# A change to a kernel

A Trainium2 kernel in raw Bass. Each change is traced through the code before it is run; then its result is given, and at the end why.

## The inputs

From the reference program:

~~~python
D_MODEL = 1024
BATCH = 1
SEQ = 256
DEPTH = 2
GROUP_HEADS = 4
HEAD_DIM = 64
GROUP_WIDTH = GROUP_HEADS * HEAD_DIM
N_GROUPS = 4
D_MIX = N_GROUPS * GROUP_WIDTH
BLOCK = 128
RET_CHUNK = 128
MLA_Q_RANK = 256
MLA_KV_RANK = 128
MLA_NOPE = 64
MLA_ROPE = 32
MLA_V = 64
ROPE_BASE = 10000.0
FORGET_BIAS_INIT = 4.0
PEER_HEADS = 8
PEER_KEYS = 128
PEER_EXPERTS = PEER_KEYS * PEER_KEYS
PEER_HALF = 128
PEER_QDIM = 2 * PEER_HALF
PEER_TOPK = 16
PEER_CHUNK = 128
EPS = 1e-6
IN_SPLITS = (GROUP_WIDTH,) * 4 + (GROUP_WIDTH,) * 3 + (GROUP_HEADS,) + (GROUP_WIDTH,) * 3 + (MLA_Q_RANK, MLA_KV_RANK, MLA_ROPE)
D_IN = sum(IN_SPLITS)
kernel_name = 'hybrid_ret_fox_sb_mla_peer'
_drawn_inputs = setup_inputs
def setup_inputs(seed: int = 0) -> dict:
    key = jax.random.key(seed)
    ks = jax.random.split(key, 16)
    f32 = jnp.float32
    def normal(k, shape, scale):
        return jax.random.normal(k, shape, f32) * scale
    def gain(k, shape):
        return 1.0 + 0.02 * jax.random.normal(k, shape, f32)
    return {
        'x': normal(ks[0], (BATCH, SEQ, D_MODEL), 1.0),
        'norm_mix': gain(ks[1], (DEPTH, D_MODEL)),
        'w_in': normal(ks[2], (DEPTH, D_MODEL, D_IN), D_MODEL ** -0.5),
        'b_forget': FORGET_BIAS_INIT + 0.5 * jax.random.normal(ks[3], (DEPTH, GROUP_HEADS), f32),
        'norm_cq': gain(ks[4], (DEPTH, MLA_Q_RANK)),
        'norm_ckv': gain(ks[5], (DEPTH, MLA_KV_RANK)),
        'w_uq': normal(ks[6], (DEPTH, MLA_Q_RANK, GROUP_HEADS * (MLA_NOPE + MLA_ROPE)), MLA_Q_RANK ** -0.5),
        'w_ukv': normal(ks[7], (DEPTH, MLA_KV_RANK, GROUP_HEADS * (MLA_NOPE + MLA_V)), MLA_KV_RANK ** -0.5),
        'head_gain': gain(ks[8], (DEPTH, D_MIX)),
        'w_out': normal(ks[9], (DEPTH, D_MIX, D_MODEL), D_MIX ** -0.5),
        'norm_ffn': gain(ks[10], (DEPTH, D_MODEL)),
        'w_query': normal(ks[11], (DEPTH, D_MODEL, PEER_HEADS * PEER_QDIM), D_MODEL ** -0.5),
        'sub_keys': normal(ks[12], (DEPTH, PEER_HEADS, 2, PEER_KEYS, PEER_HALF), PEER_HALF ** -0.5),
        'expert_u': normal(ks[13], (DEPTH, PEER_EXPERTS, D_MODEL), D_MODEL ** -0.5),
        'expert_v': normal(ks[14], (DEPTH, PEER_EXPERTS, D_MODEL), PEER_HEADS ** -0.5),
        'norm_final': gain(ks[15], (D_MODEL,)),
    }
def setup_inputs(seed=0):
    import zlib
    import numpy as np
    out = dict(_drawn_inputs(seed))
    spreads = {}
    factors = {'norm_cq': 3.09, 'norm_final': 2.886}
    for name, (base, spread) in spreads.items():
        noise = np.random.default_rng([zlib.crc32(name.encode()), seed]).standard_normal(out[name].shape)
        drawn = base * np.exp(spread * noise) if base else spread * noise
        out[name] = __import__('jax').numpy.asarray(drawn.astype(out[name].dtype))
    for name, factor in factors.items():
        out[name] = (out[name] * factor).astype(out[name].dtype)
    return out
~~~

## The kernel

This version passes the check below. Parts that the changes do not touch are left out, as marked.

~~~python
from contextlib import ExitStack
import numpy as np
import concourse.bass as bass
from concourse import mybir
F32 = mybir.dt.float32
F32R = mybir.dt.float32r
U32 = mybir.dt.uint32
ACT = mybir.ActivationFunctionType
ALU = mybir.AluOpType
AX_X = mybir.AxisListType.X
P = 128
D_MODEL = 1024
SEQ = 256
# ... lines 14 to 21 left out
PEER_HEADS = 8
PEER_KEYS = 128
TOPK = 16
EPS = 1e-6
ROPE_BASE = 10000.0
SCALE = HEAD_DIM ** -0.5
SCALE_MLA = MLA_QK ** -0.5
T = SEQ // P
# ... lines 30 to 35 stand in the diff
PAIRS = CHUNKS // 2
BLK = 3 * P
# ... lines 38 to 44 stand in the diff
    i = np.arange(P, dtype=np.float32)
    k, q = i[:, None], i[None, :]
    tri_ge = (k >= q).astype(np.float32)
# ... lines 48 to 76 left out
def hybrid_ret_fox_sb_mla_peer(nc, x, stream, gains, small, mixer_consts, fixed_consts, gain_final, out):
    with ExitStack() as ctx:
        def sb(name, shape, dt=F32):
            return ctx.enter_context(nc.sbuf_tensor(name, shape, dt))
        class Count:
            def __init__(self, name, per, first=0):
                self.sem, self.per, self.first = ctx.enter_context(nc.semaphore(name)), per, first
            def at(self, l, n):
                return l * self.per + (self.first + n)
        raw = sb("raw", [P, 4, CHUNK])
# ... lines 87 to 93 stand in the diff
        picked = sb("picked", [P, 3, T, PEER_HEADS * TOPK])
        ss = sb("ss", [P, 2, T])
        css = sb("css", [P, 2, 2, T])
        hss = sb("hss", [P, 2, 32])
        gs = sb("gs", [P, 2, T, PEER_HEADS])
# ... lines 99 to 106 stand in the diff
        rank_f = sb("rank_f", [P, 2, TOPK])
        match = sb("match", [P, 2, TOPK * TOPK])
        with nc.sbuf_tensor("act_head", [P, KT, SEQ], F32R) as act_head, \
# ... lines 110 to 120 stand in the diff
            assert used[0] <= E_TILES * SEQ, used[0]
            return arena[:, used[0] - n:used[0]]
        xn = carve(T * D_MODEL).rearrange("p (t d) -> p t d", t=T)
        wt = [carve(HEADS * BLK).rearrange("p (h n) -> p h n", h=HEADS) for _ in range(4)]
        consts = carve(MIXER_CONST_COLS)
        at, c = 0, {}
# ... lines 127 to 137 left out
        fs_t = carve(8 * SEQ).rearrange("p (j s) -> p j s", s=SEQ)
# ... lines 139 to 159 left out
        kd_t = ret_t
        ya = arena[:, c_at:c_at + 4 * T * GROUP_WIDTH].rearrange("p (g n) -> p g n", g=4)
        ysq = fs_t.rearrange("p j s -> p (j s)").rearrange("p (g n) -> p g n", g=4)
# ... lines 163 to 169 stand in the diff
        work = [ctx.enter_context(nc.psum_tensor(f"work{i}", [P, 512], F32)) for i in range(4)]
        raw_in = [Count(f"raw_in{i}", 16 * PAIRS // 2) for i in range(2)]
        head_in = Count("head_in", CHUNKS)
        rest_in = Count("rest_in", CHUNKS, 2)
# ... lines 174 to 180 stand in the diff
        x_ready = Count("x_ready", 1, 1)
        x_mid = Count("x_mid", 1)
        std_ready = Count("std_ready", 2)
# ... lines 184 to 226 left out
        hss_ready = Count("hss_ready", 1)
        hstd_ready = Count("hstd_ready", 1)
        score_out = Count("score_out", 8)
# ... lines 230 to 240 stand in the diff
        w_head_in = Count("w_head_in", E_TILES)
        w_rest_in = Count("w_rest_in", E_TILES, 2)
        out_done = Count("out_done", 0)
        act_step = Count("act_step", ACT_STEPS)
        dve_step = Count("dve_step", DVE_STEPS)
        route_step = Count("route_step", UNITS * ROUTE_STEPS)
# ... lines 247 to 254 left out
        def after_register_wait(eng):
            eng.sem_inc(passed, 1)
        block = ctx.enter_context(nc.Block())
        @block.sync
        def _(sp):
# ... lines 260 to 263 left out
            with sp.Fori(1, DEPTH * PAIRS // 2) as k:
                for slot in range(2):
                    sp.wait_ge(rest_in.sem, 4 * k + (2 * slot + rest_in.first - 2))
# ... lines 267 to 270 left out
        def _(pool):
            pool.dma_start(fixed[:], fixed_consts).then_inc(fixed_in.sem, 16)
            pool.dma_start(xs[:], x).then_inc(x_in.sem, 16)
            with pool.Fori(0, DEPTH) as l:
# ... lines 275 to 279 left out
            pool.dma_start(arena[:, 0:D_MODEL], gain_final.to_broadcast([P, D_MODEL])).then_inc(fixed_in.sem, 16)
        @block.tensor
        def _(pe):
            mm = nc.tensor.matmul
# ... lines 284 to 306 stand in the diff
                        mm(acc[2 * t + n][:], a_head(t), head[:, s, n * 512:(n + 1) * 512], start=first, stop=False)
                for t in range(T):
# ... lines 309 to 314 stand in the diff
                        ins = mm(acc[2 * t + n][:], a_head(t), rest[:, s, n * 512:(n + 1) * 512], start=False, stop=last)
                ins.then_inc(chunk_done.sem, 1)
            def wide(l, c0):
                for kt in range(KT):
                    wide_chunk(l, c0 + kt, kt % 2, lambda t: act_head[:, kt, t * P:(t + 1) * P],
                               lambda t: act_rest[:, kt, t * P:(t + 1) * P], kt == 0, kt == KT - 1)
            def turn(l, use):
                pe.wait_ge(xn_ready.sem, xn_ready.at(l, use + 1))
                for kt in range(KT):
                    for t in range(T):
                        ins = pe.transpose(work[kt // 2][:, (kt % 2) * SEQ + t * P:(kt % 2) * SEQ + (t + 1) * P],
                                           xn[:, t, kt * P:(kt + 1) * P], ident)
                    if kt % 2:
                        ins.then_inc(turned.sem, 1)
                pe.wait_ge(act_rest_in.sem, act_rest_in.at(l, 4 * use + 4))
            def keys_by_queries(o, k_t, q_t):
                mm(o[:, 0:SEQ], k_t[:, 0:P], q_t, start=True, stop=True)
                return mm(o[:, SEQ:BLK], k_t[:, P:SEQ], q_t[:, P:SEQ], start=True, stop=True)
            def weighted(g, w, v):
                for h in range(HEADS):
                    o = acc[g][:, h * HEAD_DIM:(h + 1) * HEAD_DIM]
                    mm(o, w[:, h, 0:P], v(0, h), start=True, stop=True)
                    o = acc[g][:, GROUP_WIDTH + h * HEAD_DIM:GROUP_WIDTH + (h + 1) * HEAD_DIM]
                    mm(o, w[:, h, P:SEQ], v(0, h), start=True, stop=False)
                    ins = mm(o, w[:, h, SEQ:BLK], v(1, h), start=False, stop=True)
                ins.then_inc(o_out.sem, 1)
            def rows(h):
                return slice((h % 2) * HEAD_DIM, (h % 2 + 1) * HEAD_DIM)
            with pe.Fori(0, DEPTH) as l:
                pe.wait_ge(x_ready.sem, x_ready.at(l, 0))
# ... lines 345 to 350 stand in the diff
                pe.wait_ge(bank_free.sem, bank_free.at(l, 4))
                for j in range(4):
                    for t in range(T):
                        ins = pe.transpose(work[j // 2][:, (j % 2) * SEQ + t * P:(j % 2) * SEQ + (t + 1) * P],
# ... lines 355 to 357 left out
                for h in range(HEADS):
                    keys_by_queries(work[h], ret_t[rows(h), 2 + h // 2, :], ret_t[rows(h), h // 2, :])\
# ... lines 360 to 375 left out
                mm(acc[0][:, HEADS:2 * HEADS], c["ones"], lf[:, 0, 0, :], start=False, stop=True).then_inc(fcum_out.sem, 1)
# ... lines 377 to 393 left out
                for h in range(HEADS):
                    mm(work[h][:, 0:BLK], c["tri_ge"], za[:, h, :], start=True, stop=False)
                    mm(work[h][:, P:SEQ], c["ones"], za[:, h, SEQ:BLK], start=False, stop=True).then_inc(cum_out.sem, 1)
# ... lines 397 to 413 left out
                def turn_weights(base):
                    for h in range(HEADS):
                        pe.wait_ge(soft_exp.sem, soft_exp.at(l, base + h + 1))
                        for j in range(3):
                            ins = pe.transpose(work[h][:, j * P:(j + 1) * P], soft[:, h, j * P:(j + 1) * P], ident)
# ... lines 419 to 424 left out
                for h in range(HEADS):
                    pe.wait_ge(soft_t_ready.sem, soft_t_ready.at(l, h + 1))
                    mm(work[h][:, 0:P], qd_t[0:MLA_QK, h, 0:P], kd_t[0:MLA_QK, h, 0:P], start=True, stop=True)
                    mm(work[h][:, P:BLK], qd_t[0:MLA_QK, h, P:SEQ], kd_t[0:MLA_QK, h, :], start=True, stop=True)\
# ... lines 429 to 432 left out
                weighted(3, wt[3], lambda t, h: mla_v[:, t, h, :])
                turn(l, 1)
# ... lines 435 to 442 stand in the diff
                        if t:
                            pe.wait_ge(score_in.sem, score_in.at(l, m4 + 1))
                        for m in range(4):
                            ins = mm(work[m4][:, m * P:(m + 1) * P], query_t[:, 4 * m4 + m, t * P:(t + 1) * P],
                                     keys_t[:, 4 * m4 + m, :], start=True, stop=True)
# ... lines 448 to 483 stand in the diff
                act.wait_ge(rest_in.sem, rest_in.at(l, cj - 1))
                nc.scalar.copy(head[:, slot, :], raw[:, raw_slot, :]).then_inc(head_in.sem, 1)
            def ahead(l, c0, n, j0=0):
                for j in range(j0, j0 + n):
                    split_head(l, c0 + (j + 2), j % 2, (j + 2) % 4)
# ... lines 489 to 493 left out
            def act_heads(l, use, g0):
                for b in range(4):
                    act.wait_ge(turned.sem, turned.at(l, 4 * use + b + 1))
                    for kt in (2 * b, 2 * b + 1):
                        ins = nc.scalar.activation(act_head[:, kt, :], work[b][:, (kt % 2) * SEQ:(kt % 2 + 1) * SEQ],
                                                   ACT.Copy, scale=gain[:, g0 + kt:g0 + kt + 1])
# ... lines 500 to 508 left out
            def weights_t(l, base, dst):
                for h in range(HEADS):
                    act.wait_ge(soft_turned.sem, soft_turned.at(l, base + h + 1))
                    nc.scalar.copy(dst[:, h, :], work[h][:, 0:BLK]).then_inc(soft_t_ready.sem, 1)
            eps = EPS
            with act.Fori(0, DEPTH) as l:
# ... lines 515 to 521 left out
                ahead(l, C_WIDE1, 8)
                act.wait_ge(chunk_done.sem, chunk_done.at(l, C_TALL))
                for t in range(T):
                    nc.scalar.copy(rv[:, t, :], acc[2 * t + 1][:, 0:GROUP_WIDTH])
                for t in range(T):
                    ins = nc.scalar.activation(rg[:, t, :], acc[2 * t + 1][:, GROUP_WIDTH:512], ACT.Silu)
                ins.then_inc(rv_ready.sem, 1)
# ... lines 529 to 535 stand in the diff
                for b in range(2):
                    ins = nc.scalar.copy(ret_t[:, 2 * b:2 * b + 2, :], work[b][:].rearrange("p (j s) -> p j s", s=SEQ))
                ins.then_inc(ret_t_ready.sem, 1)
                act.wait_ge(chunk_done.sem, chunk_done.at(l, C_OUT))
                for n in range(2):
                    ins = nc.scalar.copy(g2[:, 0, n * 512:(n + 1) * 512], acc[n][:])
# ... lines 542 to 544 left out
                for a, (c0, n) in enumerate(((CQ, MLA_Q_RANK), (CKV, MLA_KV_RANK))):
                    for t in range(T):
                        step(nc.scalar.activation(scratch[:, 0:n], g2[:, t, c0:c0 + n], ACT.Square,
# ... lines 548 to 551 left out
                for h in range(HEADS):
                    act.wait_ge(sc_out.sem, sc_out.at(l, h + 1))
                    nc.scalar.activation(zs[:, h, :], work[h][:, 0:BLK], ACT.Copy, scale=SCALE).then_inc(zs_ready.sem, 1)
# ... lines 555 to 577 left out
                for a, dst in enumerate((qd_t, kd_t)):
                    for b in range(2):
                        ins = nc.scalar.copy(dst[0:MLA_QK, 2 * b:2 * b + 2, :],
# ... lines 581 to 591 left out
                act_heads(l, 1, G_HEAD)
                ahead(l, C_OUT, 8)
# ... lines 594 to 604 stand in the diff
                        act.wait_ge(score_out.sem, score_out.at(l, 4 * t + m4 + 1))
# ... lines 606 to 635 stand in the diff
            act.wait_ge(x_ready.sem, DEPTH + 1)
            for t in range(T):
                nc.scalar.activation(arena[:, (2 + t) * D_MODEL:(3 + t) * D_MODEL], xs[:, t, :], ACT.Square,
                                     accum_out=ss[:, 0, t:t + 1]).then_inc(act_step.sem, 1)
            act.wait_ge(act_step.sem, DEPTH * ACT_STEPS + 2)
# ... lines 641 to 646 left out
        def _(dve):
            tt, ts = nc.vector.tensor_tensor, nc.vector.tensor_scalar
            dve.sem_inc(rest_in.sem, 2)
            dve.sem_inc(unit_done.sem, 1)
            dve.sem_inc(gate_used.sem, 2)
            dve.sem_inc(w_rest_in.sem, 2)
            dve.wait_ge(x_in.sem, 16)
            dve.sem_inc(x_ready.sem, 1)
            def split_rest(l, cj, slot, raw_slot):
                dve.wait_ge(head_in.sem, head_in.at(l, cj + 1))
                dve.wait_ge(chunk_done.sem, chunk_done.at(l, cj - 1))
                tt(rest[:, slot, :], raw[:, raw_slot, :], head[:, slot, :].bitcast(F32), ALU.subtract)\
# ... lines 659 to 665 stand in the diff
                for t in range(T):
                    ins = ts(xn[:, t, :], xs[:, t, :], ss[:, 1, t:t + 1], None, ALU.mult)
                ins.then_inc(xn_ready.sem, 1)
            def act_rests(l, use, g0):
                for b in range(4):
                    dve.wait_ge(act_head_in.sem, act_head_in.at(l, 4 * use + b + 1))
                    for kt in (2 * b, 2 * b + 1):
                        ins = nc.vector.scalar_tensor_tensor(
                            out=act_rest[:, kt, :], in0=work[b][:, (kt % 2) * SEQ:(kt % 2 + 1) * SEQ],
                            scalar=gain[:, g0 + kt:g0 + kt + 1], in1=act_head[:, kt, :].bitcast(F32),
                            op0=ALU.mult, op1=ALU.subtract)
                    ins.then_inc(act_rest_in.sem, 1)
            def rope(dst, src, table, heads, half, tmp, step):
                n = 2 * half
# ... lines 680 to 682 left out
                tt(a, src, cos[:, None, :].to_broadcast([P, heads, n]), ALU.mult)
                tt(b[:, :, 0:half], src[:, :, half:n], sin[:, None, 0:half].to_broadcast([P, heads, half]), ALU.mult)
                step(tt(b[:, :, half:n], src[:, :, 0:half], sin[:, None, half:n].to_broadcast([P, heads, half]), ALU.mult))
                ins = tt(dst, a, b, ALU.add)
# ... lines 687 to 690 left out
            def weights_max(l, base, n, scale, step):
                for h in range(HEADS):
# ... lines 693 to 695 left out
                    step(tt(soft[:, h, :], work[h][:, 0:BLK], c["causal"], ALU.add))
                    nc.vector.reduce_max(mx[:, 2 * n, 0, h:h + 1], soft[:, h, 0:P], AX_X)
                    step(nc.vector.reduce_max(mx[:, 2 * n, 1, h:h + 1], soft[:, h, P:BLK], AX_X))
                    ts(mx[:, 2 * n + 1, :, h], mx[:, 2 * n, :, h], -scale, None, ALU.mult).then_inc(soft_max.sem, 1)
# ... lines 700 to 707 stand in the diff
                dve.wait_ge(small_in.sem, small_in.at(l, 48))
                for t in range(T):
                    ahead(l, C_TALL, 2, 2 * t)
# ... lines 711 to 716 left out
                ahead(l, C_TALL, 4, 4)
                ahead(l, C_WIDE2, 8)
                dve.wait_ge(chunk_done.sem, chunk_done.at(l, C_OUT))
# ... lines 720 to 724 left out
                tt(lf[:, 0, :, :], g2[:, :, FF:FF + HEADS],
                   gain[:, None, G_BF:G_BF + HEADS].to_broadcast([P, T, HEADS]), ALU.add).then_inc(ff_ready.sem, 1)
# ... lines 727 to 733 left out
                for h in range(HEADS):
                    dve.wait_ge(sa_out.sem, sa_out.at(l, h + 1))
                    tt(wt[0][:, h, :], work[h][:, 0:BLK], decay[:, h, :], ALU.mult).then_inc(wa_ready.sem, 1)
# ... lines 737 to 743 left out
                nc.vector.scalar_tensor_tensor(out=lf[:, 0, :, :], in0=lf[:, 0, :, :], scalar=0.0, in1=lf[:, 1, :, :],
                                               op0=ALU.min, op1=ALU.subtract).then_inc(ls_ready.sem, 1)
# ... lines 746 to 749 left out
                ts(fc[:, :, 8 + HEADS:16], cum, -1.0 / SCALE, None, ALU.mult).then_inc(fc_ready.sem, 1)
# ... lines 751 to 759 left out
                tt(za[:, :, :], za[:, :, :], strict, ALU.mult).then_inc(sp_ready.sem, 1)
# ... lines 761 to 769 left out
                for h in range(HEADS):
                    dve.wait_ge(cum_out.sem, cum_out.at(l, h + 1))
                    tt(zs[:, h, :], zs[:, h, :], work[h][:, 0:BLK], ALU.subtract).then_inc(logw_ready.sem, 1)
                weights_max(l, 0, 0, SCALE, step)
                dve.wait_ge(ew_ready.sem, ew_ready.at(l, 1))
                tt(wt[2][:, :, :], za[:, :, :], strict, ALU.mult).then_inc(wc_ready.sem, 1)
# ... lines 776 to 797 left out
                for g in range(4):
                    ins = tt(xn[:, :, g * GROUP_WIDTH:(g + 1) * GROUP_WIDTH].rearrange("p t (h d) -> p t h d", d=HEAD_DIM),
                             ya[:, g, :].rearrange("p (t h d) -> p t h d", t=T, d=HEAD_DIM),
                             hss[:, 1, 8 * g:8 * g + 8].rearrange("p (t h) -> p t h", t=T)[:, :, :, None]
                             .to_broadcast([P, T, HEADS, HEAD_DIM]), ALU.mult)
                step(ins)
                tt(xn[:, :, 0:GROUP_WIDTH], xn[:, :, 0:GROUP_WIDTH], rg[:, :, :], ALU.mult).then_inc(xn_ready.sem, 1)
                act_rests(l, 1, G_HEAD)
                ahead(l, C_OUT, 8)
                def add_residual(done):
                    dve.wait_ge(chunk_done.sem, chunk_done.at(l, done))
                    for t in range(T):
                        for n in range(2):
                            x_part = xs[:, t, n * 512:(n + 1) * 512]
                            ins = tt(x_part, x_part, acc[2 * t + n][:], ALU.add)
                    return ins
                add_residual(C_QUERY).then_inc(x_mid.sem, 1)
# ... lines 815 to 919 stand in the diff
            nc.vector.reciprocal(ss[:, 1, :], ss[:, 1, :]).then_inc(dve_step.sem, 1)
            dve.wait_ge(dve_step.sem, DEPTH * DVE_STEPS + 1)
            dve.wait_ge(fixed_in.sem, 32)
            for t in range(T):
                ins = nc.vector.scalar_tensor_tensor(out=xs[:, t, :], in0=xs[:, t, :], scalar=ss[:, 1, t:t + 1],
                                                     in1=arena[:, 0:D_MODEL], op0=ALU.mult, op1=ALU.mult)
            ins.then_inc(rot_ready.sem, 1)
def stream_layout(w_in, w_out, w_query, expert_u, expert_v):
# ... lines 928 to 933 left out
    def tall(m):
        return m.reshape(KT, P, -1, P).transpose(2, 1, 0, 3).reshape(-1, P, CHUNK)
    second = np.concatenate([fv, sv, cq, ckv, kr, ff], 1)
    second = np.pad(second, ((0, 0), (0, D_MODEL - second.shape[1])))
# ... lines 938 to 975 left out
~~~

## The check

Each version is built for the chip and then run in the instruction-level simulator with its race detector on. The run must end, and the outputs must be finite and agree with the reference within bounds. A version can fail by a data race, a semaphore race, a deadlock, NaN or inf, wrong values, a read of memory that it has not written, or a refusal by the build. The simulator fills memory that was never written with NaN and refuses most reads of bytes that still belong to an earlier tile. The race detector takes semaphore waits and drains, with what follows from them, as order. Queue order serves between TensorE's matmuls and transposes, except in the row-tile case below; on another engine it does not order a compute instruction's write after an earlier compute instruction's read, whatever the distance. It also counts as data races, when nothing orders them, two engines on one PSUM bank and 32-partition quadrant, reads included; two matmuls from different row tiles of one tiling mode into one bank and quadrant; and two Pool instructions in which different Q7 cores both read or both write the same 16 partitions, the cores being counted from each operand's start partition. A wait on an engine's compute instruction covers its earlier compute instructions. Most reads of SBUF or PSUM bytes last written under another tensor's name are refused, padding included.

## Change 1, to the kernel above

~~~diff
--- before.py
+++ after.py
@@ -30,6 +30,7 @@
 KT = D_MODEL // P
 CHUNK = KT * P
 E_TILES = PEER_KEYS
+HALF = E_TILES // 2
 C_WIDE1, C_TALL, C_WIDE2, C_OUT, C_QUERY, C_U = 0, 8, 16, 24, 32, 48
 C_V = C_U + E_TILES
 CHUNKS = C_V + E_TILES
@@ -38,7 +39,7 @@
 FV, SV, CQ, CKV, KR, FF = 0, 256, 512, 768, 896, 928
 NEG_BIG = -1e30
 NEG_OUT = -3.0e38
-ACT_STEPS, DVE_STEPS, ROUTE_STEPS = 12, 43, 19
+ACT_STEPS, DVE_STEPS, ROUTE_STEPS = 12, 41, 16
 G_MIX, G_HEAD, G_FFN, G_CQ, G_CKV, G_BF, GAINS = 0, 8, 16, 24, 26, 27, 31
 W_UQ, W_UKV, W_KEYS, SMALL = 0, 768, 1280, 1280 + 16 * PEER_KEYS
 def constants():
@@ -87,7 +88,7 @@
         head = sb("head", [P, 2, CHUNK], F32R)
         rest = sb("rest", [P, 2, CHUNK], F32R)
         xs = sb("xs", [P, T, D_MODEL])
-        arena = sb("arena", [P, (E_TILES + 1) * SEQ])
+        arena = sb("arena", [P, E_TILES * SEQ])
         gain = sb("gain", [P, GAINS])
         fixed = sb("fixed", [P, 2 * P])
         ident, iota = fixed[:, 0:P], fixed[:, P:2 * P]
@@ -99,8 +100,9 @@
         top_v = sb("top_v", [P, 2, TOPK])
         top_i = sb("top_i", [P, 2, TOPK], U32)
         top_f = sb("top_f", [P, 2, TOPK])
-        left = sb("left", [P, TOPK * TOPK])
+        left = sb("left", [P, 2, P])
         cand = sb("cand", [P, TOPK * TOPK])
+        stage = sb("stage", [P, 2, P])
         best_v = sb("best_v", [P, TOPK])
         best_i = sb("best_i", [P, TOPK], U32)
         rank_i = sb("rank_i", [P, 2, TOPK], U32)
@@ -110,11 +112,10 @@
                 nc.sbuf_tensor("act_rest", [P, KT, SEQ], F32R) as act_rest:
             pass
         picked_t = sb("picked_t", [P, 3, SEQ])
-        hot1 = sb("hot1", [P, 8, P])
-        hot2 = sb("hot2", [P, 8, P])
+        hot1 = sb("hot1", [P, 2, 4, HALF])
+        hot2 = sb("hot2", [P, 2, 4, P])
         w_head = sb("w_head", [P, 2, SEQ], F32R)
         w_rest = sb("w_rest", [P, 2, SEQ], F32R)
-        sb("rest_of_act", [P, 256])
         used = [0]
         def carve(n):
             used[0] += n
@@ -163,7 +164,7 @@
         query_t = arena[:, T * D_MODEL:T * D_MODEL + 16 * SEQ].rearrange("p (m s) -> p m s", s=SEQ)
         assert 16 * SEQ <= 4 * HEADS * BLK
         acts = arena[:, 0:E_TILES * SEQ].rearrange("p (i s) -> p i s", s=SEQ)
-        SCORE_SLOT = E_TILES + 1 - T * PEER_HEADS
+        SCORE_SLOT = E_TILES - T * PEER_HEADS
         def scores(unit):
             return arena[:, bass.ds((unit + SCORE_SLOT) * SEQ, SEQ)]
         acc = [ctx.enter_context(nc.psum_tensor(f"acc{i}", [P, 512], F32)) for i in range(4)]
@@ -174,7 +175,7 @@
         head_free = Count("head_free", CHUNKS, 2)
         chunk_done = Count("chunk_done", CHUNKS, 2)
         TALLS = 4 + 8 + E_TILES // 2
-        bank_free = Count("bank_free", TALLS, 4)
+        bank_free = Count("bank_free", TALLS, 2)
         fixed_in = Count("fixed_in", 0)
         x_in = Count("x_in", 0)
         small_in = Count("small_in", 48)
@@ -230,11 +231,12 @@
         score_in = Count("score_in", 8)
         UNITS = T * PEER_HEADS
         unit_done = Count("unit_done", UNITS, 1)
-        gate_ready = Count("gate_ready", 1)
         gate_exp = Count("gate_exp", 1)
         gates_done = Count("gates_done", 1)
         picked_turned = Count("picked_turned", 1)
-        GROUPS = SEQ // 4
+        picked_t_in = Count("picked_t_in", 1)
+        staged = Count("staged", UNITS)
+        GROUPS = 2 * SEQ // 4
         hot_ready = Count("hot_ready", GROUPS)
         gate_out = Count("gate_out", GROUPS)
         gate_used = Count("gate_used", GROUPS, 2)
@@ -284,23 +286,33 @@
             pe.sem_inc(head_free.sem, 2)
             pe.sem_inc(chunk_done.sem, 2)
             pe.wait_ge(fixed_in.sem, 16)
-            def tall_block(l, c0, use0):
-                for j in range(8):
+            def tall_block(l, c0, pair0, between=None):
+                for j in range(4):
                     s, bank = j % 2, work[j // 2]
                     o = bank[:, (j % 2) * SEQ:(j % 2 + 1) * SEQ]
                     if j % 2 == 0:
-                        pe.wait_ge(bank_free.sem, bank_free.at(l, use0 + (j // 2 - 3)))
+                        pe.wait_ge(bank_free.sem, bank_free.at(l, pair0 + (j // 2 - 1)))
                     pe.wait_ge(head_in.sem, head_in.at(l, c0 + (j + 1)))
                     for kt in range(KT):
                         w = head[:, s, kt * P:(kt + 1) * P]
                         mm(o, w, act_head[:, kt, :], start=(kt == 0), stop=False)
                         ins = mm(o, w, act_rest[:, kt, :], start=False, stop=False)
                     ins.then_inc(head_free.sem, 1)
+                    if between:
+                        between(j)
                     pe.wait_ge(rest_in.sem, rest_in.at(l, c0 + (j + 1)))
                     for kt in range(KT):
-                        ins = mm(o, rest[:, s, kt * P:(kt + 1) * P], act_head[:, kt, :], start=False, stop=(kt == KT - 1))
+                        ins = mm(o, rest[:, s, kt * P:(kt + 1) * P], act_head[:, kt, :],
+                                 start=False, stop=(kt == KT - 1))
                     ins.then_inc(chunk_done.sem, 1)
-            def wide_chunk(l, cj, s, a_head, a_rest, first, last):
+            def gates_of(l, n, b):
+                pe.wait_ge(hot_ready.sem, hot_ready.at(l, n + 1))
+                pe.wait_ge(gate_used.sem, gate_used.at(l, n - 1))
+                for q in range(4):
+                    ins = mm(work[2 + b][:, q * HALF:(q + 1) * HALF], hot2[:, b, q, :], hot1[:, b, q, :],
+                             start=True, stop=True)
+                ins.then_inc(gate_out.sem, 1)
+            def wide_chunk(l, cj, s, a_head, a_rest, first, last, between=None):
                 pe.wait_ge(head_in.sem, head_in.at(l, cj + 1))
                 for t in range(T):
                     for n in range(2):
@@ -309,6 +321,8 @@
                     for n in range(2):
                         ins = mm(acc[2 * t + n][:], a_rest(t), head[:, s, n * 512:(n + 1) * 512], start=False, stop=False)
                 ins.then_inc(head_free.sem, 1)
+                if between:
+                    between()
                 pe.wait_ge(rest_in.sem, rest_in.at(l, cj + 1))
                 for t in range(T):
                     for n in range(2):
@@ -345,6 +359,7 @@
                 turn(l, 0)
                 wide(l, C_WIDE1)
                 tall_block(l, C_TALL, 0)
+                tall_block(l, C_TALL + 4, 2)
                 pe.wait_ge(rot_ready.sem, rot_ready.at(l, 1))
                 pe.wait_ge(rv_ready.sem, rv_ready.at(l, 1))
                 wide(l, C_WIDE2)
@@ -435,8 +450,8 @@
                 wide(l, C_OUT)
                 turn(l, 2)
                 after_register_wait(pe)
-                with pe.Fori(0, 2) as half:
-                    tall_block(l, C_QUERY + half * 8, 4 + half * 4)
+                with pe.Fori(0, 4) as k:
+                    tall_block(l, C_QUERY + k * 4, 4 + k * 2)
                 pe.wait_ge(bank_free.sem, bank_free.at(l, 4 + 8))
                 for t in range(T):
                     for m4 in range(4):
@@ -448,36 +463,35 @@
                         ins.then_inc(score_out.sem, 1)
                 pe.wait_ge(score_in.sem, score_in.at(l, 8))
                 after_register_wait(pe)
-                with pe.Fori(0, E_TILES // 8) as u:
-                    tall_block(l, C_U + u * 8, 12 + u * 4)
-                pe.wait_ge(bank_free.sem, bank_free.at(l, TALLS))
+                with pe.Fori(0, UNITS) as u:
+                    tall_block(l, C_U + u * 4, 12 + u * 2)
                 pe.wait_ge(gates_done.sem, gates_done.at(l, 1))
                 for a in range(3):
                     for t in range(T):
-                        ins = pe.transpose(work[a // 2][:, (a % 2) * SEQ + t * P:(a % 2) * SEQ + (t + 1) * P],
+                        ins = pe.transpose(work[2 + a // 2][:, (a % 2) * SEQ + t * P:(a % 2) * SEQ + (t + 1) * P],
                                            picked[:, a, t, :], ident)
                 ins.then_inc(picked_turned.sem, 1)
-                with pe.Fori(0, GROUPS // 2) as g:
-                    for b in range(2):
-                        pe.wait_ge(hot_ready.sem, hot_ready.at(l, 2 * g + (b + 1)))
-                        pe.wait_ge(gate_used.sem, gate_used.at(l, 2 * g + (b - 1)))
-                        for q in range(4):
-                            ins = mm(work[2 + b][:, q * P:(q + 1) * P], hot2[:, 4 * b + q, :], hot1[:, 4 * b + q, :],
-                                     start=True, stop=True)
-                        ins.then_inc(gate_out.sem, 1)
-                def v_block(i0, first, last):
+                pe.wait_ge(picked_t_in.sem, picked_t_in.at(l, 1))
+                after_register_wait(pe)
+                with pe.Fori(0, HALF // 4) as u:
+                    tall_block(l, C_U + HALF + u * 4, 12 + HALF // 2 + u * 2,
+                               lambda j: gates_of(l, 4 * u + j, j % 2))
+                def v_block(i0, first, last, with_gates):
                     for j in range(4):
                         pe.wait_ge(w_head_in.sem, w_head_in.at(l, i0 + (j + 1)))
                         pe.wait_ge(w_rest_in.sem, w_rest_in.at(l, i0 + (j + 1)))
                         wide_chunk(l, C_V + i0 + j, j % 2, lambda t: w_head[:, j % 2, t * P:(t + 1) * P],
-                                   lambda t: w_rest[:, j % 2, t * P:(t + 1) * P], first and j == 0, last and j == 3)
-                v_block(0, True, False)
-                with pe.Fori(1, E_TILES // 4 - 1) as v:
-                    v_block(4 * v, False, False)
-                v_block(E_TILES - 4, False, True)
+                                   lambda t: w_rest[:, j % 2, t * P:(t + 1) * P], first and j == 0, last and j == 3,
+                                   (lambda: gates_of(l, GROUPS // 2 + i0 + j, j % 2)) if with_gates else None)
+                v_block(0, True, False, True)
+                with pe.Fori(1, HALF // 4) as v:
+                    v_block(4 * v, False, False, True)
+                with pe.Fori(HALF // 4, E_TILES // 4 - 1) as v:
+                    v_block(4 * v, False, False, False)
+                v_block(E_TILES - 4, False, True, False)
         @block.scalar
         def _(act):
-            act.sem_inc(bank_free.sem, 4)
+            act.sem_inc(bank_free.sem, 2)
             def split_head(l, cj, slot, raw_slot):
                 act.wait_ge(raw_in[raw_slot // 2].sem, raw_in[raw_slot // 2].at(l, 4 * (cj + (4 - raw_slot))))
                 act.wait_ge(head_free.sem, head_free.at(l, cj - 1))
@@ -529,7 +543,7 @@
                 for b in range(4):
                     ahead(l, C_TALL, 2, 2 * b)
                     act.wait_ge(chunk_done.sem, chunk_done.at(l, C_TALL + 2 * b + 2))
-                    nc.scalar.copy(fs_t[:, 2 * b:2 * b + 2, :], work[b][:].rearrange("p (j s) -> p j s", s=SEQ))\
+                    nc.scalar.copy(fs_t[:, 2 * b:2 * b + 2, :], work[b % 2][:].rearrange("p (j s) -> p j s", s=SEQ))\
                         .then_inc(bank_free.sem, 1)
                 ahead(l, C_WIDE2, 8)
                 act.wait_ge(ret_turned.sem, ret_turned.at(l, 1))
@@ -594,11 +608,11 @@
                 act.wait_ge(x_mid.sem, x_mid.at(l, 1))
                 std(l, 1, step)
                 act_heads(l, 2, G_FFN)
-                with act.Fori(0, 2) as half:
-                    for b in range(4):
-                        ahead(l, C_QUERY + half * 8, 2, 2 * b)
-                        act.wait_ge(chunk_done.sem, chunk_done.at(l, C_QUERY + half * 8 + (2 * b + 2)))
-                        nc.scalar.copy(query_t[:, bass.ds(half * 8 + 2 * b, 2), :],
+                with act.Fori(0, 4) as k:
+                    for b in range(2):
+                        ahead(l, C_QUERY + k * 4, 2, 2 * b)
+                        act.wait_ge(chunk_done.sem, chunk_done.at(l, C_QUERY + k * 4 + (2 * b + 2)))
+                        nc.scalar.copy(query_t[:, bass.ds(k * 4 + 2 * b, 2), :],
                                        work[b][:].rearrange("p (j s) -> p j s", s=SEQ)).then_inc(bank_free.sem, 1)
                 for t in range(T):
                     for m4 in range(4):
@@ -606,30 +620,41 @@
                         at = (SCORE_SLOT + t * PEER_HEADS + 2 * m4) * SEQ
                         nc.scalar.copy(arena[:, at:at + 512], work[m4][:]).then_inc(score_in.sem, 1)
                 nc.scalar.preload_act_table(ACT.Gelu)
-                with act.Fori(0, E_TILES // 8) as u:
-                    act.wait_ge(unit_done.sem, unit_done.at(l, u))
-                    for b in range(4):
-                        ahead(l, C_U + u * 8, 2, 2 * b)
-                        act.wait_ge(chunk_done.sem, chunk_done.at(l, C_U + u * 8 + (2 * b + 2)))
-                        nc.scalar.activation(acts[:, bass.ds(u * 8 + 2 * b, 2), :],
+                def activations(i0):
+                    for b in range(2):
+                        ahead(l, C_U + i0, 2, 2 * b)
+                        act.wait_ge(chunk_done.sem, chunk_done.at(l, C_U + i0 + (2 * b + 2)))
+                        nc.scalar.activation(acts[:, bass.ds(i0 + 2 * b, 2), :],
                                              work[b][:].rearrange("p (j s) -> p j s", s=SEQ), ACT.Gelu)\
                             .then_inc(bank_free.sem, 1)
-                act.wait_ge(gate_ready.sem, gate_ready.at(l, 1))
+                with act.Fori(0, UNITS) as u:
+                    act.wait_ge(unit_done.sem, unit_done.at(l, u))
+                    nc.scalar.copy(stage[:, :, :], scores(u).rearrange("p (a n) -> p a n", a=2)).then_inc(staged.sem, 1)
+                    activations(u * 4)
+                act.wait_ge(unit_done.sem, unit_done.at(l, UNITS))
                 nc.scalar.activation(picked[:, 2, :, :], picked[:, 2, :, :], ACT.Exp).then_inc(gate_exp.sem, 1)
+                nc.scalar.preload_act_table(ACT.Gelu)
+                with act.Fori(0, HALF // 4) as u:
+                    activations(HALF + u * 4)
                 def weight_head(i, slot):
                     act.wait_ge(chunk_done.sem, chunk_done.at(l, C_V + i - 1))
                     act.wait_ge(w_rest_in.sem, w_rest_in.at(l, i - 1))
                     nc.scalar.copy(w_head[:, slot, :], acts[:, i, :]).then_inc(w_head_in.sem, 1)
                 def v_block(i0, last):
                     for j in range(4):
+                        if isinstance(i0, int) and i0 + j + 1 == HALF:
+                            act.wait_ge(gate_used.sem, gate_used.at(l, GROUPS))
                         if not (last and j == 3):
                             weight_head(i0 + (j + 1), (j + 1) % 2)
                         if not (last and j >= 2):
                             split_head(l, C_V + i0 + (j + 2), j % 2, (j + 2) % 4)
-                act.wait_ge(gate_used.sem, gate_used.at(l, GROUPS))
+                act.wait_ge(gate_used.sem, gate_used.at(l, GROUPS // 2))
                 weight_head(0, 0)
                 v_block(0, False)
-                with act.Fori(1, E_TILES // 4 - 1) as v:
+                with act.Fori(1, HALF // 4 - 1) as v:
+                    v_block(4 * v, False)
+                v_block(HALF - 4, False)
+                with act.Fori(HALF // 4, E_TILES // 4 - 1) as v:
                     v_block(4 * v, False)
                 v_block(E_TILES - 4, True)
                 assert step.n == ACT_STEPS, step.n
@@ -659,7 +684,7 @@
                     .then_inc(rest_in.sem, 1)
             def ahead(l, c0, n, j0=0):
                 for j in range(j0, j0 + n):
-                    split_rest(l, c0 + (j + 2), j % 2, (j + 2) % 4)
+                    split_rest(l, c0 + (j + 1), (j + 1) % 2, (j + 1) % 4)
             def norm_tokens(l, use, step):
                 dve.wait_ge(std_ready.sem, std_ready.at(l, use + 1))
                 step(nc.vector.reciprocal(ss[:, 1, :], ss[:, 1, :]))
@@ -700,8 +725,7 @@
             with dve.Fori(0, DEPTH) as l:
                 step = Steps(dve, dve_step, l)
                 norm_tokens(l, 0, step)
-                for j in range(2):
-                    split_rest(l, j, j, j)
+                split_rest(l, 0, 0, 0)
                 act_rests(l, 0, G_MIX)
                 ahead(l, C_WIDE1, 8)
                 dve.wait_ge(chunk_done.sem, chunk_done.at(l, C_TALL))
@@ -815,105 +839,126 @@
                 dve.wait_ge(x_mid.sem, x_mid.at(l, 1))
                 norm_tokens(l, 1, step)
                 act_rests(l, 2, G_FFN)
-                with dve.Fori(0, 2) as half:
-                    ahead(l, C_QUERY + half * 8, 8)
+                with dve.Fori(0, 4) as k:
+                    ahead(l, C_QUERY + k * 4, 4)
                 dve.wait_ge(score_in.sem, score_in.at(l, 8))
                 after_register_wait(dve)
                 with dve.Fori(0, UNITS) as u:
-                    n_step = [0]
-                    def rstep(ins):
+                    marks = [0]
+                    def mark(ins):
                         ins.then_inc(route_step.sem, 1)
-                        n_step[0] += 1
-                        dve.wait_ge(route_step.sem, l * route_step.per + u * ROUTE_STEPS + n_step[0])
+                        marks[0] += 1
+                        return marks[0]
+                    def seen(n):
+                        dve.wait_ge(route_step.sem, l * route_step.per + u * ROUTE_STEPS + n)
                         after_register_wait(dve)
-                    def pass_chunk(j):
-                        split_rest(l, C_U + u * 8 + (j + 2), j % 2, (j + 2) % 4)
-                    s = scores(u)
-                    def top16(part, values, index):
-                        rstep(nc.vector.max(part[:, 0:8], values))
-                        nc.vector.max_index(index[:, 0:8], part[:, 0:8], values)
-                        work_v = left[:, 0:values.shape[1]]
-                        rstep(nc.vector.match_replace(work_v, part[:, 0:8], values, NEG_OUT))
-                        rstep(nc.vector.max(part[:, 8:16], work_v))
-                        rstep(nc.vector.max_index(index[:, 8:16], part[:, 8:16], work_v))
-                    pass_chunk(0)
-                    rstep(nc.vector.tensor_copy(cand[:, :], s))
-                    top16(top_v[:, 0, :], cand[:, 0:P], top_i[:, 0, :])
-                    pass_chunk(1)
-                    top16(top_v[:, 1, :], cand[:, P:2 * P], top_i[:, 1, :])
-                    pass_chunk(2)
-                    nc.vector.tensor_copy(top_f[:, :, :], top_i[:, :, :])
-                    rstep(tt(cand[:, :].rearrange("p (a b) -> p a b", a=TOPK),
-                             top_v[:, 0, :, None].to_broadcast([P, TOPK, TOPK]),
-                             top_v[:, 1, None, :].to_broadcast([P, TOPK, TOPK]), ALU.add))
-                    pass_chunk(3)
-                    best = best_v
-                    top16(best, cand[:, :], best_i)
-                    pass_chunk(4)
+                    vec = nc.vector
+                    first_s, second_s = stage[:, 0, :], stage[:, 1, :]
+                    ahead(l, C_U + u * 4, 1)
+                    dve.wait_ge(staged.sem, staged.at(l, u + 1))
+                    after_register_wait(dve)
+                    a = mark(vec.max(top_v[:, 0, 0:8], first_s))
+                    b = mark(vec.max(top_v[:, 1, 0:8], second_s))
+                    seen(a)
+                    vec.max_index(top_i[:, 0, 0:8], top_v[:, 0, 0:8], first_s)
+                    a = mark(vec.match_replace(left[:, 0, :], top_v[:, 0, 0:8], first_s, NEG_OUT))
+                    seen(b)
+                    vec.max_index(top_i[:, 1, 0:8], top_v[:, 1, 0:8], second_s)
+                    b = mark(vec.match_replace(left[:, 1, :], top_v[:, 1, 0:8], second_s, NEG_OUT))
+                    seen(a)
+                    a = mark(vec.max(top_v[:, 0, 8:16], left[:, 0, :]))
+                    seen(b)
+                    b = mark(vec.max(top_v[:, 1, 8:16], left[:, 1, :]))
+                    ahead(l, C_U + u * 4, 1, 1)
+                    seen(b)
+                    vec.max_index(top_i[:, 0, 8:16], top_v[:, 0, 8:16], left[:, 0, :])
+                    a = mark(vec.max_index(top_i[:, 1, 8:16], top_v[:, 1, 8:16], left[:, 1, :]))
+                    b = mark(tt(cand[:, :].rearrange("p (a b) -> p a b", a=TOPK),
+                                top_v[:, 0, :, None].to_broadcast([P, TOPK, TOPK]),
+                                top_v[:, 1, None, :].to_broadcast([P, TOPK, TOPK]), ALU.add))
+                    seen(a)
+                    vec.tensor_copy(top_f[:, :, :], top_i[:, :, :])
+                    seen(b)
+                    a = mark(vec.max(best_v[:, 0:8], cand[:, :]))
+                    seen(a)
+                    vec.max_index(best_i[:, 0:8], best_v[:, 0:8], cand[:, :])
+                    left_c = left[:, :, :].rearrange("p a n -> p (a n)")
+                    a = mark(vec.match_replace(left_c, best_v[:, 0:8], cand[:, :], NEG_OUT))
+                    ahead(l, C_U + u * 4, 1, 2)
+                    seen(a)
+                    seen(mark(vec.max(best_v[:, 8:16], left_c)))
+                    seen(mark(vec.max_index(best_i[:, 8:16], best_v[:, 8:16], left_c)))
                     ts(rank_i[:, 0, :], best_i[:, :], 4, None, ALU.logical_shift_right)
-                    rstep(ts(rank_i[:, 1, :], best_i[:, :], 15, None, ALU.bitwise_and))
-                    rstep(nc.vector.tensor_copy(rank_f[:, :, :], rank_i[:, :, :]))
-                    for a in range(2):
-                        ins = tt(match[:, a, :].rearrange("p (k r) -> p k r", k=TOPK),
-                                 rank_f[:, a, :, None].to_broadcast([P, TOPK, TOPK]),
-                                 iota[:, None, 0:TOPK].to_broadcast([P, TOPK, TOPK]), ALU.is_equal)
-                    rstep(ins)
-                    pass_chunk(5)
-                    for a in range(2):
-                        m = match[:, a, :].rearrange("p (k r) -> p k r", k=TOPK)
-                        ins = tt(m, m, top_f[:, a, None, :].to_broadcast([P, TOPK, TOPK]), ALU.mult)
-                    rstep(ins)
-                    pass_chunk(6)
-                    for a in range(2):
-                        ins = nc.vector.reduce_sum(rank_f[:, a, :], match[:, a, :].rearrange("p (k r) -> p k r", k=TOPK), AX_X)
-                    rstep(ins)
-                    pass_chunk(7)
-                    flat = picked[:, :, :, :].rearrange("p a t n -> p a (t n)")
-                    nc.vector.tensor_copy(flat[:, 0:2, bass.ds(u * TOPK, TOPK)], rank_f[:, :, :])
-                    nc.vector.tensor_copy(flat[:, 2, bass.ds(u * TOPK, TOPK)], best[:, :]).then_inc(unit_done.sem, 1)
-                    assert n_step[0] == ROUTE_STEPS, n_step[0]
-                dve.wait_ge(unit_done.sem, unit_done.at(l, UNITS))
+                    a = mark(ts(rank_i[:, 1, :], best_i[:, :], 15, None, ALU.bitwise_and))
+                    flat = picked[:, :, :, :].rearrange("p a t n -> p a (t n)")[:, :, bass.ds(u * TOPK, TOPK)]
+                    ts(flat[:, 2, :], best_v[:, :], best_v[:, 0:1], None, ALU.subtract)
+                    seen(a)
+                    seen(mark(vec.tensor_copy(rank_f[:, :, :], rank_i[:, :, :])))
+                    m = match[:, :, :].rearrange("p a (k r) -> p (a k) r", k=TOPK)
+                    seen(mark(tt(m, rank_f[:, :, :].rearrange("p a k -> p (a k)")[:, :, None]
+                                 .to_broadcast([P, 2 * TOPK, TOPK]),
+                                 iota[:, None, 0:TOPK].to_broadcast([P, 2 * TOPK, TOPK]), ALU.is_equal)))
+                    m = match[:, :, :].rearrange("p a (k r) -> p a k r", k=TOPK)
+                    a = mark(tt(m, m, top_f[:, :, None, :].to_broadcast([P, 2, TOPK, TOPK]), ALU.mult))
+                    ahead(l, C_U + u * 4, 1, 3)
+                    seen(a)
+                    vec.reduce_sum(flat[:, 0:2, :], m, AX_X).then_inc(unit_done.sem, 1)
+                    assert marks[0] == ROUTE_STEPS, marks[0]
                 gate = picked[:, 2, :, :].rearrange("p t (h k) -> p (t h) k", k=TOPK)
                 gsum = gs[:, :, :, :].rearrange("p a t h -> p a (t h)")
-                step(nc.vector.tensor_copy(gsum[:, 0, :], gate[:, :, 0]))
-                tt(gate, gate, gsum[:, 0, :, None].to_broadcast([P, UNITS, TOPK]), ALU.subtract).then_inc(gate_ready.sem, 1)
                 dve.wait_ge(gate_exp.sem, gate_exp.at(l, 1))
                 step(nc.vector.reduce_sum(gsum[:, 0, :], gate, AX_X))
                 step(nc.vector.reciprocal(gsum[:, 1, :], gsum[:, 0, :]))
                 tt(gate, gate, gsum[:, 1, :, None].to_broadcast([P, UNITS, TOPK]), ALU.mult).then_inc(gates_done.sem, 1)
                 dve.wait_ge(picked_turned.sem, picked_turned.at(l, 1))
-                nc.vector.tensor_copy(picked_t[:, 0:2, :], work[0][:].rearrange("p (a s) -> p a s", a=2))
-                step(nc.vector.tensor_copy(picked_t[:, 2, :], work[1][:, 0:SEQ]))
+                nc.vector.tensor_copy(picked_t[:, 0:2, :], work[2][:].rearrange("p (a s) -> p a s", a=2))
+                nc.vector.tensor_copy(picked_t[:, 2, :], work[3][:, 0:SEQ]).then_inc(picked_t_in.sem, 1)
+                dve.wait_ge(picked_t_in.sem, picked_t_in.at(l, 1))
                 after_register_wait(dve)
-                with dve.Fori(0, GROUPS // 2) as g:
-                    for b in range(2):
-                        for q in range(4):
-                            tok = g * 8 + (4 * b + q)
-                            ts(hot2[:, 4 * b + q, :], iota, picked_t[:, 1, bass.ds(tok, 1)],
-                               picked_t[:, 2, bass.ds(tok, 1)], ALU.is_equal, ALU.mult)
-                            ins = ts(hot1[:, 4 * b + q, :], iota, picked_t[:, 0, bass.ds(tok, 1)], None, ALU.is_equal)
-                        ins.then_inc(hot_ready.sem, 1)
-                    for b in range(2):
-                        dve.wait_ge(gate_out.sem, gate_out.at(l, 2 * g + (b + 1)))
-                        a = acts[:, :, bass.ds(g * 8 + 4 * b, 4)]
-                        tt(a, a, work[2 + b][:].rearrange("p (q i) -> p i q", q=4), ALU.mult).then_inc(gate_used.sem, 1)
+                def make_hot(half, g, b):
+                    now = bass.ds(4 * g, 4) if not isinstance(g, int) else slice(4 * g, 4 * g + 4)
+                    tt(hot1[:, b, :, :], iota[:, None, half * HALF:(half + 1) * HALF].to_broadcast([P, 4, HALF]),
+                       picked_t[:, 0, now, None].to_broadcast([P, 4, HALF]), ALU.is_equal)
+                    for q in range(4):
+                        tok = bass.ds(4 * g + q, 1) if not isinstance(g, int) else slice(4 * g + q, 4 * g + q + 1)
+                        ins = ts(hot2[:, b, q, :], iota, picked_t[:, 1, tok], picked_t[:, 2, tok],
+                                 ALU.is_equal, ALU.mult)
+                    ins.then_inc(hot_ready.sem, 1)
+                def apply_gates(half, g, b):
+                    dve.wait_ge(gate_out.sem, gate_out.at(l, half * (GROUPS // 2) + g + 1))
+                    now = bass.ds(4 * g, 4) if not isinstance(g, int) else slice(4 * g, 4 * g + 4)
+                    a = acts[:, half * HALF:(half + 1) * HALF, now]
+                    tt(a, a, work[2 + b][:, 0:4 * HALF].rearrange("p (q i) -> p i q", q=4), ALU.mult)\
+                        .then_inc(gate_used.sem, 1)
+                with dve.Fori(0, HALF // 4) as u:
+                    for j in range(4):
+                        make_hot(0, 4 * u + j, j % 2)
+                        ahead(l, C_U + HALF + u * 4, 1, j)
+                        apply_gates(0, 4 * u + j, j % 2)
                 def weight_rest(i, slot):
                     dve.wait_ge(w_head_in.sem, w_head_in.at(l, i + 1))
                     dve.wait_ge(chunk_done.sem, chunk_done.at(l, C_V + i - 1))
                     tt(w_rest[:, slot, :], acts[:, i, :], w_head[:, slot, :].bitcast(F32), ALU.subtract)\
                         .then_inc(w_rest_in.sem, 1)
-                def v_block(i0, last):
+                def v_block(i0, last, with_gates):
                     for j in range(4):
+                        if with_gates:
+                            make_hot(1, i0 + j, j % 2)
                         if not (last and j == 3):
-                            weight_rest(i0 + (j + 1), (j + 1) % 2)
-                        if not (last and j >= 2):
-                            split_rest(l, C_V + i0 + (j + 2), j % 2, (j + 2) % 4)
-                dve.wait_ge(gate_used.sem, gate_used.at(l, GROUPS))
+                            ahead(l, C_V + i0, 1, j)
+                            if not (with_gates and j == 3):
+                                weight_rest(i0 + (j + 1), (j + 1) % 2)
+                        if with_gates:
+                            apply_gates(1, i0 + j, j % 2)
+                            if j == 3:
+                                weight_rest(i0 + (j + 1), (j + 1) % 2)
                 weight_rest(0, 0)
-                v_block(0, False)
-                with dve.Fori(1, E_TILES // 4 - 1) as v:
-                    v_block(4 * v, False)
-                v_block(E_TILES - 4, True)
+                v_block(0, False, True)
+                with dve.Fori(1, HALF // 4) as v:
+                    v_block(4 * v, False, True)
+                with dve.Fori(HALF // 4, E_TILES // 4 - 1) as v:
+                    v_block(4 * v, False, False)
+                v_block(E_TILES - 4, True, False)
                 add_residual(CHUNKS).then_inc(x_ready.sem, 1)
                 assert step.n == DVE_STEPS, step.n
             dve.wait_ge(std_ready.sem, DEPTH * 2 + 1)
~~~

### Trace

1. Hunks in order.
- HALF = 64. DVE_STEPS 43→41, ROUTE_STEPS 19→16.
- arena loses 256 columns; `left` keeps 256 floats as [P,2,P]; `stage` [P,2,P] is new; hot1 becomes [P,2,4,64], hot2 [P,2,4,128]; `rest_of_act` goes.
- SCORE_SLOT = 128−16 = 112. bank_free first 4→2. gate_ready goes; picked_t_in and staged arrive; GROUPS 64→128.
- PE: tall_block covers 4 chunks on work[0..1]; gates_of uses work[2+b]; wide_chunk gets a `between`.
- ACT: fs copy uses work[b % 2]; QUERY, U and V loops are recut; `stage` is copied.
- DVE: `ahead` shifts from j+2 to j+1; routing, gates and V loops are rewritten.

2. Space. arena −1024 B, rest_of_act −1024 B, stage +1024 B, hot1 1024→512 floats −2048 B, hot2 unchanged. The total falls. The names act_head/act_rest are released by `with ... pass`, and later tensors overlay them: picked_t 768, hot1 512, hot2 1024, w_head 512, w_rest 512, in floats. That is 3328, against act_head+act_rest = 2·8·256 = 4096. Formerly 768+1024+1024+512+512+256 = 4096 exactly.

3. So does the overlay now collide in time? act_head spans floats 0–2047 and act_rest 2048–4095. picked_t is 0–767, hot1 768–1279, hot2 1280–2303, w_head 2304–2815, w_rest 2816–3327. Whatever sb comes next would start at 3328 if it were allocated afterwards; the printed lines show only PSUM tensors and carves after w_rest, though lines 127–159 are partly unseen. More important is the use in time: the second U half runs `tall_block(l, C_U + HALF + u * 4, ...)`, reading act_head and act_rest, while DVE writes picked_t, hot1 and hot2. If they share bytes, this destroys the operands.

4. Check that hunk context. The printed lines are `with nc.sbuf_tensor("act_head", ...) as act_head, \`, then a diff context of `nc.sbuf_tensor("act_rest", [P, KT, SEQ], F32R) as act_rest:` and `pass`, followed by `picked_t = sb(...)`. The diff removes neither the `with` nor `pass`. Leaving the `with` frees both tensors, and the old pad `rest_of_act` brought the sum to exactly 4096 floats, which confirms that the five tensors overlay them.

5. In the old code was the overlay safe? Old PE did every U block, then `pe.wait_ge(bank_free.sem, bank_free.at(l, TALLS))`, then the transposes; DVE wrote picked_t after picked_turned, when all tall blocks were finished. Safe. The new order: first U half (chunks 0–63), transposes, `pe.wait_ge(picked_t_in...)`, then 16 tall_blocks for chunks 64–127. Each reads `act_head[:, kt, :]` for kt 0–7. DVE's `nc.vector.tensor_copy(picked_t[:, 0:2, :], work[2]...)` runs before picked_t_in.

6. By bytes: picked_t 0–767 floats equals act_head kt 0, 1, 2. hot1 768–1279 covers kt 3–4. hot2 1280–2303 covers kt 5–7 and act_rest kt 0. Chunk C_U+64 then has as moving operand `act_head[:, 0, :]`, which is picked_t row 0, the first expert indices. Ordering: `picked_t_in` orders that write before the PE read, so for picked_t it is no race but a read of bytes last written under another tensor's name, which the check refuses. Does the allocator reuse addresses at all? `rest_of_act` as an otherwise unused 256-float pad makes sense only if it does: a stack that returns to the mark on leaving the context. If the memory were not reused, the early `with ... pass` would be pointless.

7. Could another line keep act_head alive? Nothing printed re-enters it, and the diff would show a change. The second half of U reads act_head on every trip u = 0..15. The finding stands on the printed lines.

8. Which symptom comes first? On layer 0, before the second U half: are act_head/act_rest written under their own names first? act_heads(l,0,…) writes them at layer start; use 2 is the last write (G_FFN). Then picked_t is written. PE at u=0, j=0 issues `mm(o, w, act_head[:, 0, :], start=True...)` after picked_t_in: a refused read (G). Alternatively a race on hot1: DVE's `make_hot(0, 0, 0)` follows `picked_t_in`, and PE's `act_head[:, 3, :]` reads of the same chunk have no wait on it, since hot_ready is waited only in between(0), after the head matmuls. hot1[:,0] is floats 768–1023, exactly act_head kt 3. So the hot1 write and the kt 3 read are unordered: a data race too.

9. Is there anything on picked_t itself that races? In the first half, the last tall block (u=15) reads act_head; DVE's picked_t write waits on picked_turned, whose PE transposes follow those matmuls in the queue, and a wait covers earlier instructions of that engine. Ordered. So the first conflicting event is PE's act_head kt 0 read of picked_t bytes, after picked_t_in, with kt 3 later in the same run of matmuls. The PE also has to wait for `head_in.at(l, C_U+64+1)`, but the kt 0 read is reached on every schedule.

10. Remaining places: earlier deadlock? Setup bank_free 2: tall pair p waits at(p−1), that is count p+1; pairs 0,1 pass at 2. The score phase waits `at(l, 12)` = 14 = 2 + 4 + 8 released: reached. U first half: pairs 12–43, 32 pairs = 16·2. Second: 12+32 = 44–75; TALLS = 4+8+64 = 76. Consistent. For C_TALL pairs, `ahead(l, C_TALL, 2, 2 * b)` and work[b % 2] match.

11. DVE `ahead` j+1: layer start splits chunk 0, then WIDE1 gives 1–8, and the tall runs continue; C_U+u·4 passes give 49..52. PE needs rest chunk 48, provided by the last QUERY call (k=3,j=3: 32+12+4 = 48). The last V: j=3 is skipped, so chunks end at CHUNKS−1. ACT splits head j+2 with head slot j%2, waiting head_free.at(cj−1), matching. Slot (j+1)%2 in rest waits chunk_done.at(cj−1), so chunk cj−2 is done. Closed.

12. Stage: `scores(u)` sits at 112+u; activations(4u) write chunks to 63 in the first half, below 112; query_t reaches slot 8+16 = 24, read before. Second half writes 64–127 over scores only after unit_done.at(UNITS). Marks count: 2, 2, 2, then a,b 2, then max 1, match_replace 1, max 1, max_index 1, rank_i 1, rank_f 1, is_equal 1, mult 1 = 16. Matches.

13. Stage overwrite waits unit_done.at(l,u), which covers DVE's earlier reads. work[3] scores were read by ACT before score_in 8, then transposes use work[2..3]: ordered. Gates in V use hot and w_head, after U ends, so no overlay clash there.

14. Ranking. The second U half reads act_head and act_rest after their bytes have been taken by picked_t and hot1/hot2. The kt 0 read of picked_t bytes is ordered and certain; the hot1 write against kt 3 is unordered. The forecast turns on which the checker reports first: the refused read comes at the first matmul of C_U+64, before kt 3. A read of another tensor's bytes is the forecast, with a data race next.

Verdict before the run: it reads memory that it has not written, or goes out of bounds (chance of passing: 4 in 100).

### Result

The version read memory that it had not written, or went out of bounds.

~~~text
RuntimeError: Attempt to read data for sbuf tensor act_head (id: 29) accessed memory that's potentially conflicting with
  - picked_t (line 81, 
~~~

## Trying a fix

Step 6 found this: `act_head` (id 29) is the tensor read, `picked_t` the one now on its bytes; the message is cut at line 81. Both operands need bytes that no later tensor takes, so allocating both through `sb` also clears `hot1` and `hot2`.

~~~diff
--- before.py
+++ after.py
@@ -109,7 +109,6 @@
         rank_f = sb("rank_f", [P, 2, TOPK])
         match = sb("match", [P, 2, TOPK * TOPK])
-        with nc.sbuf_tensor("act_head", [P, KT, SEQ], F32R) as act_head, \
-                nc.sbuf_tensor("act_rest", [P, KT, SEQ], F32R) as act_rest:
-            pass
+        act_head = sb("act_head", [P, KT, SEQ], F32R)
+        act_rest = sb("act_rest", [P, KT, SEQ], F32R)
         picked_t = sb("picked_t", [P, 3, SEQ])
         hot1 = sb("hot1", [P, 2, 4, HALF])
~~~

Separate bytes close both the refused read and the race of step 8, and no wait changes. The five later tensors now add 13312 bytes per partition. Printed tensors then total about 212270 of about 212,800 usable bytes, so an unseen allocation of over roughly 550 bytes would break the build. The smaller arena makes this fit. The interleaved gates and V blocks have not run yet, but their counts close on recounting. Chance of passing: 87 in 100.

The patched version passed the check.

The patch cures the fault: the run passes with both operands on their own bytes, though the patched version was not run on a chip. It gives up the byte sharing and keeps the rest of the change. The cause's "need bytes that no later tensor takes" is too strong: `w_head` and `w_rest` are first written after the last U chunk and could still share. The forecast allowed for unseen allocations; the build fits.

## Why change 1 failed

The deciding rule comes from the check: most reads of bytes last written under another tensor's name are refused. Before the change, PE finished every `C_U` chunk before the transposes, and DVE wrote `picked_t` only after `picked_turned`, so no read of `act_head` or `act_rest` was left in that layer. A chip would be harmed (not run): by the code, PE would multiply by expert indices and gate values in place of activations.

The trace in hindsight. The forecast was right, by the true cause. Step 6 decided it. Recounted: 768+512+1024+512+512 = 3328 against 4096; `hot1[:, 0]` on floats 768–1023 is kt 3; `at(l, 12)` is 14 in layer 0; the routing marks sum to 16. The reuse of addresses was inferred from the pad and the empty `with`, and the message confirms it. The second fault, in step 8, comes from the same overlay and was not reported; it is gone in the patched version, where `hot1` has its own bytes. Step 3 leaned partly on left-out lines for what is allocated later, without affecting the result. It also has DVE write `picked_t` while the second U half runs; as step 6 says, that write comes before `picked_t_in`, and only the `hot1` and `hot2` writes fall within the half. Step 8 says that `act_heads` writes both operands; it writes `act_head`, and `act_rests` on DVE writes `act_rest`. Neither slip changes the finding.

To carry over. When a change moves work so that a tensor is read later than before, and that tensor was allocated in a scope already closed, list the tensors that took its bytes and check that none can be written between the tensor's own last write and its new last read.
